# Multi-layer network: gated recurrences, convolution, pooling, attention and feed-forward blocks

A Trainium2 kernel in Tile, and a series of changes to it. Each change is traced through the code, then its result is given.

The kernel runs 512 tokens of width 1024 through a chain of mixer, cross-attention and feed-forward stages, with the residual held in four SBUF tiles `self.r`. Weights are loaded by `chunk` through tag `raw`, split into a high and a low part in tag `w`, and multiplied by three matmuls per product in `mm3`. Accumulators come from `bank` (tag `mm`) and short-lived PSUM tiles from `xbank` (tag `aux`), while activations live in the shared tag `big`. The two recurrences go through `recur`, where `staged` runs `advance` for token tile t + 1 before `readout` for token tile t. No semaphore is written by hand: the framework derives the waits between accesses to a tile from the reads and writes of that tile and hands out slots per tag in the order of the code.

## The inputs

The reference program's inputs, by name, type and shape:

~~~text
x: float32 [1, 512, 1024]
mem: float32 [1, 256, 1024]
lb_param: float32 [3, 512]
mem_ln_g: float32 [1024]
mem_ln_b: float32 [1024]
ab_w_in: float32 [1, 1024, 3072]
hg_norm_g: float32 [1, 512]
cv_w: float32 [1, 31, 1, 512]
cv_b: float32 [1, 512]
cv_ln_g: float32 [1, 512]
cv_ln_b: float32 [1, 512]
ab_w_out: float32 [1, 1024, 1024]
pool_w: float32 [1, 4, 256, 256]
pool_scale: float32 [1, 1024]
ln_mix_g: float32 [2, 1024]
ln_mix_b: float32 [2, 1024]
xa_wq: float32 [2, 1024, 1024]
xa_wk: float32 [2, 1024, 1024]
xa_wv: float32 [2, 1024, 1024]
xa_wo: float32 [2, 1024, 1024]
ln_xa_g: float32 [2, 1024]
ln_xa_b: float32 [2, 1024]
ffn_wg: float32 [2, 1024, 2816]
ffn_wu: float32 [2, 1024, 2816]
ffn_wd: float32 [2, 2816, 1024]
ln_ffn_g: float32 [2, 1024]
ln_ffn_b: float32 [2, 1024]
a_w_in_2: float32 [1, 1024, 3088]
a_w_gk2_2: float32 [1, 16, 512]
a_b_gk_2: float32 [1, 512]
a_onorm_2: float32 [1, 256]
a_w_out_2: float32 [1, 1024, 1024]
kv_norm_2: float32 [1024]
w_kv_2: float32 [1024, 256]
b_w_q_2: float32 [1, 1024, 1024]
b_sinks_2: float32 [1, 16]
b_w_out_2: float32 [1, 1024, 1024]
rel_table_2: float32 [32, 16]
ln_mix_2: float32 [2, 1024]
ln_mlp_2: float32 [2, 1024]
w_up_2: float32 [2, 1024, 4096]
w_down_2: float32 [2, 4096, 1024]
ln_final_2: float32 [1024]
~~~

## The kernel

This version passes the check below. Parts that the changes do not touch are left out, as marked.

~~~python
from contextlib import ExitStack, contextmanager
import numpy as np
import concourse.bass as bass
import concourse.bacc as bacc
import concourse.tile as tile
from concourse import mybir
from concourse.bass_utils import run_bass_kernel_spmd
F32 = mybir.dt.float32
F32R = mybir.dt.float32r
I32 = mybir.dt.int32
AF = mybir.ActivationFunctionType
ALU = mybir.AluOpType
AX = mybir.AxisListType
ALPHA = 4.0 ** 0.25
LN_EPS = 1e-5
RMS_EPS = 1e-6
HG_SCALE_KEYS = 128
D_FF = 2816
IDENT = 0
TRI = 128
REV = 256
POOLR = 384
NCONST = 448
TRI_B = 448
REV_B = 576
NSHAPE = 704
EACH = ((0,), (1,), (2,), (3,))
HALVES = ((0, 1), (2, 3))
BIAS_W = 384
def shape_constants():
    c = np.zeros((128, NSHAPE), np.float32)
    i = np.arange(128)
    c[:, IDENT:IDENT + 128] = np.eye(128)
    for size, tri, rev in ((32, TRI, REV), (64, TRI_B, REV_B)):
        same = (i[:, None] // size) == (i[None, :] // size)
        c[:, tri:tri + 128] = same & (i[:, None] <= i[None, :])
        c[:, rev:rev + 128] = same & (i[:, None] > i[None, :])
    for g, w in enumerate((2, 4, 8, 16)):
        c[:, POOLR + 16 * g:POOLR + 16 * g + 16] = 1.0 / np.minimum(np.arange(1, 17), w)
    return c
# ... lines 41 to 51 left out
class Net:
    def __init__(self, tc, a, ctx):
        self.tc, self.nc, self.a = tc, tc.nc, a
        pool = lambda name, bufs, **kw: ctx.enter_context(tc.tile_pool(name=name, bufs=bufs, **kw))
# ... lines 56 to 65 left out
        self.consts = self.const.tile([128, NCONST], F32, name="consts")
        nc.sync.dma_start(self.consts, a["consts"][:, :NCONST])
        self.ident = self.consts[:, IDENT:IDENT + 128]
        self.gains_T = self.const.tile([128, 40], F32, name="gains_T")
        self.half = self.const.tile([128, 8], F32, name="half")
        nc.gpsimd.memset(self.half, -0.5)
        self.r = []
        for t in range(4):
            self.r.append(self.const.tile([128, 1024], F32, name=f"r{t}"))
            nc.sync.dma_start(self.r[t], a["x"][0, t * 128:(t + 1) * 128, :])
            if t == 1:
                self.first = self.chunk(a["ab_w_in"][0], 2560)
    @contextmanager
    def later(self, by):
        p = self.tc.cur_priority
        self.tc.cur_priority = p + by
        yield
        self.tc.cur_priority = p
    def nm(self, s):
        self.n += 1
        return f"{s}_{self.n}"
    def slot(self, shape, dt=F32, name="s"):
        return self.big.tile(shape, dt, tag="big", name=self.nm(name))
    def wt(self, shape, tag, dt=F32, bufs=2):
        return self.work.tile(shape, dt, tag=tag, name=self.nm(tag), bufs=bufs)
    def st(self, shape, tag):
        if len(shape) == 3:
            return self.small.tile(shape, F32, tag="bn", name=self.nm(tag), bufs=4)
        t = self.small.tile([128, 8], F32, tag="st", name=self.nm(tag), bufs=16)
        return t[:, :shape[1]]
    def bank(self, shape):
        return self.mm.tile(shape, F32, tag="mm", name=self.nm("mm"))
    def xbank(self, shape):
        return self.aux.tile(shape, F32, tag="aux", name=self.nm("aux"))
    def bload(self, dst, ap):
        self.nc.sync.dma_start(dst, ap.unsqueeze(0).broadcast_to(list(dst.shape)))
    def bcast(self, ap, tag, width):
        t = self.work.tile([128, width], F32, tag=tag, name=self.nm(tag), bufs=2)
        self.bload(t, ap)
        return t
    def bslot(self, ap):
        t = self.slot([128, 1024], name="gain")
        self.bload(t, ap)
        return t
    def tmp(self):
        return self.wt([128, 512], "tmp", bufs=3)
    def split(self, hi, lo, src):
        self.nc.scalar.activation(hi, src, AF.Copy)
        self.nc.vector.tensor_tensor(lo, src, hi.bitcast(F32), ALU.subtract)
    def chunk(self, W, c0, w=512, k0=0, nk=8, ahead=150, gain=None):
        nc = self.nc
        units = []
        with self.tc.high_priority(offset=ahead):
            for k in range(k0, k0 + nk, 2):
                raw = self.rawp.tile([128, 2, w], F32, tag="raw", name=self.nm("raw"))
                nc.sync.dma_start(
                    raw, W[k * 128:(k + 2) * 128, c0:c0 + w].rearrange("(k p) c -> p k c", p=128))
                u = self.wp.tile([128, 2, 2, w], F32R, tag="w", name=self.nm("w"))
                if gain is None:
                    self.split(u[:, 0], u[:, 1], raw)
                else:
                    for i in range(2):
                        g = gain[:, k + i:k + i + 1]
                        nc.scalar.activation(u[:, 0, i], raw[:, i], AF.Identity, scale=g)
                        nc.vector.scalar_tensor_tensor(u[:, 1, i], raw[:, i], g, u[:, 0, i].bitcast(F32),
                                                       ALU.mult, ALU.subtract)
                units.append(u)
        return units
    def mm3(self, ps, lh, ll, rh, rl, start, stop):
        nc = self.nc
        nc.tensor.matmul(ps, lh, rh, start=start, stop=False)
        nc.tensor.matmul(ps, lh, rl, start=False, stop=False)
        nc.tensor.matmul(ps, ll, rh, start=False, stop=stop)
    def lin_a(self, xT, W, c0, evac, w=512, halves=False, width=512, **kw):
        units = kw.pop("units", None) or self.chunk(W, c0, w, **kw)
        nf = w // 128
        spans = [(0, width // 2), (width // 2, width)] if halves else [(0, width)]
        for t0, t1 in spans:
            ps = [self.bank([128, t1 - t0]) for _ in range(nf)]
            for k in range(8):
                u = units[k // 2]
                xh, xl = xT(k)
                for f in range(nf):
                    sl = slice(f * 128, f * 128 + 128)
                    self.mm3(ps[f], u[:, 0, k % 2, sl], u[:, 1, k % 2, sl],
                             xh[:, t0:t1], xl[:, t0:t1], k == 0, k == 7)
            for f in range(nf):
                evac(f, ps[f], t0, t1)
    def mm_b(self, ps, tiles, xT, units, ks, nk):
        for k in ks:
            u = units[k // 2]
            xh, xl = xT(k)
            for i, t in enumerate(tiles):
                tk = slice(t * 128, t * 128 + 128)
                self.mm3(ps[i], xh[:, tk], xl[:, tk], u[:, 0, k % 2], u[:, 1, k % 2], k == 0, k == nk - 1)
    def lin_b(self, xT, W, c0, evac, w=512, k0=0, nk=8, groups=((0, 1, 2, 3),), **kw):
        units = self.chunk(W, c0, w, k0, nk, **kw)
        for tiles in groups:
            ps = [self.bank([128, w]) for _ in tiles]
            self.mm_b(ps, tiles, xT, units, range(nk), nk)
            for i, t in enumerate(tiles):
                evac(t, ps[i])
    def pair_view(self, hi, lo):
        return lambda k: (hi[k // 4][:, k % 4, :], lo[k // 4][:, k % 4, :])
    def new_xT(self, name="xT", n=2):
        hi = [self.slot([128, 4, 512], F32R, name + "h") for _ in range(n)]
        lo = [self.slot([128, 4, 512], F32R, name + "l") for _ in range(n)]
        return hi, lo
    def transpose4(self, src):
        ps = self.xbank([128, 4, 128])
        for j in range(4):
            self.nc.tensor.transpose(ps[:, j, :], src[:, j * 128:j * 128 + 128], self.ident)
        return ps
    def to_T(self, src, hi, lo, t, half):
        ps = self.transpose4(src)
        tk = slice(t * 128, t * 128 + 128)
        self.split(hi[half][:, :, tk], lo[half][:, :, tk], ps)
    def rstd(self, var, out, eps, scale=None):
        nc = self.nc
        n = out.shape[-1]
        if scale is None:
            nc.gpsimd.tensor_scalar(out, var, eps, None, ALU.add)
        else:
            nc.gpsimd.tensor_scalar(out, var, scale, eps, ALU.mult, ALU.add)
        nc.gpsimd.tensor_tensor(out, out, self.half[:, :n], ALU.pow)
    def ln_stats(self, parts, eps=LN_EPS):
        nc = self.nc
        st = self.st([128, len(parts), 6], "bn")
        for i, p in enumerate(parts):
            nc.vector.bn_stats(st[:, i, :], p)
        mv = self.st([128, 2], "mv")
        nc.vector.bn_aggr(mv, st)
        rs = self.st([128, 1], "rs")
        self.rstd(mv[:, 1:2], rs, eps)
        return mv, rs
    def ln_tile(self, x, g, b, dst=None):
        nc = self.nc
        dst = x if dst is None else dst
        mv, rs = self.ln_stats([x[:, :512], x[:, 512:]])
        nc.vector.scalar_tensor_tensor(dst, x, mv[:, 0:1], g, ALU.subtract, ALU.mult)
        nc.vector.scalar_tensor_tensor(dst, dst, rs[:, 0:1], b, ALU.mult, ALU.add)
    def resid(self, t, ps, c0, first=False):
        r = self.r[t][:, c0:c0 + 512]
        if first:
            self.nc.vector.scalar_tensor_tensor(r, r, ALPHA, ps, ALU.mult, ALU.add)
        else:
            self.nc.vector.tensor_tensor(r, r, ps, ALU.add)
    def hgrn_mixer(self):
        nc, a = self.nc, self.a
        W = a["ab_w_in"][0]
# ... lines 216 to 231 left out
        acc = self.slot([128, 4, 512], name="acc")
        def ev_gate(f, ps, t0, t1):
            nc.scalar.activation(u[:, f, t0:t1], ps, AF.Sigmoid)
        def ev_a(f, ps, t0, t1):
            nc.vector.tensor_tensor(u[:, f, t0:t1], u[:, f, t0:t1], ps, ALU.mult)
        self.lin_a(xT, W, 2560, ev_gate, halves=True, units=self.first)
# ... lines 238 to 251 left out
        lf = self.slot([128, 4, 512], name="lf")
        kt = self.slot([128, 4, 512], name="kt")
        ke = self.slot([128, 4, 512], name="ke")
        def ev_f(t, ps):
            nc.scalar.activation(lf[:, t], ps, AF.Sigmoid)
            nc.scalar.activation(kt[:, t], ps, AF.Sigmoid, scale=-1.0)
            nc.vector.tensor_tensor(lf[:, t], lf[:, t], om, ALU.mult)
            nc.vector.tensor_tensor(lf[:, t], lf[:, t], lb, ALU.add)
            nc.vector.tensor_tensor(kt[:, t], kt[:, t], om, ALU.mult)
        self.lin_b(xT, W, 512, ev_f)
        v = self.slot([128, 4, 512], name="v")
        self.lin_b(xT, W, 1024, lambda t, ps: nc.scalar.activation(v[:, t], ps, AF.Copy))
        nc.scalar.activation(lf, lf, AF.Ln)
        with self.later(3000):
            self.conv(u, acc, cwT)
        qt = self.slot([128, 4, 512], name="qt")
        dec = pack2[:, 3, 256:320].rearrange("p (t h c) -> p t h c", t=4, h=4)
        for t in range(4):
            self.cums(t, lf[:, t], kt[:, t], ke[:, t], qt[:, t], dec[:, t], TRI, REV, 32)
        self.lin_b(xT, W, 0, lambda t, ps: nc.vector.tensor_tensor(qt[:, t], qt[:, t], ps, ALU.mult))
        self.kv_k(0, mT)
        self.kv_v(0, mT)
        g = self.slot([128, 4, 512], name="g")
        self.bload(hg, a["hg_norm_g"][0])
        def ev_g(t, ps):
            nc.scalar.activation(g[:, t], ps, AF.Silu)
            nc.gpsimd.tensor_tensor(g[:, t], g[:, t], hg, ALU.mult)
        self.masked = [pack2[:, i, :].rearrange("p (h t) -> p h t", h=4) for i in range(2)]
        nc.gpsimd.memset(pack2[:, 0:2, :], 0.0)
        col = lambda x: lambda t, h: x[:, t, h * 128:h * 128 + 128]
        self.recur(qt, kt, ke, col(v), dec, TRI, 32, 128, col(qt))
        self.lin_b(xT, W, 1536, ev_g)
        yh, yl = self.new_xT("yT")
        for t in range(4):
            nc.gpsimd.tensor_tensor(qt[:, t], qt[:, t], g[:, t], ALU.mult)
            self.to_T(qt[:, t, :], yh, yl, t, 0)
        self.bload(cg, a["cv_ln_g"][0])
        self.bload(cb, a["cv_ln_b"][0])
        for t in range(4):
            ps = self.xbank([128, 4, 128])
            for f in range(4):
# ... lines 293 to 302 left out
        Wo = a["ab_w_out"][0]
        self.lin_b(yT, Wo, 0, lambda t, ps: self.resid(t, ps, 0, True))
        self.lin_b(yT, Wo, 512, self.tail(512, True, (lg, lb_), self.next_split()), groups=EACH)
    def gains(self, name, l):
        return self.bcast(self.a[name + "_g"][l], "w4k", 1024), self.bcast(self.a[name + "_b"][l], "w4k", 1024)
    def tail(self, c0, first, norm, nxt):
        def ev(t, ps):
            self.resid(t, ps, c0, first)
            if norm is not None:
                self.ln_tile(self.r[t], *norm)
            nxt(t)
        return ev
    def next_split(self):
        hi, lo = self.hi, self.lo = self.new_xT()
        def nxt(t):
            for half in range(2):
                self.to_T(self.r[t][:, half * 512:half * 512 + 512], hi, lo, t, half)
        return nxt
    def next_raw(self):
        self.xraw = [self.slot([128, 4, 512], name="xraw") for _ in range(2)]
        def nxt(t):
            for half in range(2):
                ps = self.transpose4(self.r[t][:, half * 512:half * 512 + 512])
                self.nc.scalar.activation(self.xraw[half][:, :, t * 128:t * 128 + 128], ps, AF.Copy)
        return nxt
    def rms_scale(self, t):
        ss = self.st([128, 1], "ss1")
        sq = self.zbuf()
        self.nc.scalar.activation(sq, self.r[t], AF.Square, accum_out=ss)
        rs = self.st([128, 1], "rs")
        self.rstd(ss, rs, RMS_EPS, 1.0 / 1024)
        return rs, sq
    def zbuf(self):
        return self.slot([128, 1024], name="z")
    def load_gains(self):
        nc, a = self.nc, self.a
        rows = self.tmp()[:40, :128]
        for i, g in enumerate((a["ln_mix_2"][0], a["ln_mix_2"][1], a["ln_mlp_2"][0], a["ln_mlp_2"][1], a["kv_norm_2"])):
            nc.gpsimd.dma_start(rows[8 * i:8 * i + 8, :], g.rearrange("(k p) -> k p", p=128))
        ps = self.xbank([128, 40])
        nc.tensor.transpose(ps, rows, self.ident[:40, :40])
        nc.scalar.activation(self.gains_T, ps, AF.Copy)
    def gain(self, i):
        return self.gains_T[:, 8 * i:8 * i + 8]
    def next_unit(self):
        hi, lo = self.hi, self.lo = self.new_xT()
        def nxt(t):
            rs, z = self.rms_scale(t)
            self.nc.scalar.activation(z, self.r[t], AF.Identity, scale=rs)
            for half in range(2):
                self.to_T(z[:, half * 512:half * 512 + 512], hi, lo, t, half)
        return nxt
    def next_out(self, g, out):
        def nxt(t):
            rs, z = self.rms_scale(t)
            self.nc.vector.scalar_tensor_tensor(z, self.r[t], rs, g, ALU.mult, ALU.mult)
            self.nc.sync.dma_start(out[0, t * 128:(t + 1) * 128, :], z)
        return nxt
    def conv(self, u, acc, cwT):
        nc = self.nc
        for lag in range(31):
            for f in range(4):
# ... lines 365 to 369 left out
                elif f == 3:
                    p = self.wt([128, 512], "conv", bufs=1)[:, lag:]
                    nc.scalar.activation(p, src, AF.Identity, scale=col)
                    nc.gpsimd.tensor_tensor(dst, dst, p, ALU.add)
                else:
                    nc.vector.scalar_tensor_tensor(dst, src, col, dst, ALU.mult, ALU.add)
    def cums(self, t, lf, kt, ke, qt, dec, tri, rev, size, scale=1.0):
        nc = self.nc
        pb = self.xbank([128, 512])
        nc.tensor.matmul(pb, self.consts[:, tri:tri + 128], lf, start=True, stop=True)
        pr = self.xbank([128, 512])
        nc.tensor.matmul(pr, self.consts[:, rev:rev + 128], lf, start=True, stop=True)
        nc.scalar.activation(qt, pb, AF.Exp, scale=scale)
        nc.scalar.activation(ke, pr, AF.Exp, scale=scale)
        nc.vector.tensor_tensor(ke, ke, kt, ALU.mult)
        nc.scalar.activation(lf, pb, AF.Exp, scale=-scale)
        nc.vector.tensor_tensor(kt, kt, lf, ALU.mult)
        pd = self.transpose4(qt)
        nc.vector.tensor_copy(dec, pd[:, :, size - 1::size])
    def recur(self, qt, kt, ke, vh, dec, tri, size, dv, out):
        states = {}
        def intra(t):
            states[t] = self.advance(t, qt, kt, ke, vh, dec, states.get(t - 1), tri, size, dv)
            return states[t]
        self.staged(range(4), intra, lambda t, got: self.readout(t, got, states.get(t - 1), vh, size, dv, out))
    def advance(self, t, qt, kt, ke, vh, dec, before, tri, size, dv):
        nc = self.nc
        nch = 128 // size
        ps = self.transpose4(qt[:, t, :])
        qT = self.tmp().rearrange("p (h t) -> p h t", h=4)
        nc.scalar.activation(qT, ps, AF.Copy)
        ps = self.transpose4(kt[:, t, :])
        kT = self.tmp().rearrange("p (h t) -> p h t", h=4)
        nc.scalar.activation(kT, ps, AF.Copy)
        sc = self.xbank([128, 4, 128])
        for h in range(4):
            nc.tensor.matmul(sc[:, h, :], kT[:, h, :], qT[:, h, :], start=True, stop=True)
        P = self.masked[t % 2]
        mask = self.consts[:, tri:tri + 128].bitcast(I32).unsqueeze(1).broadcast_to([128, 4, 128])
        nc.vector.copy_predicated(P, mask, sc)
        new = self.slot([128, nch, 4, dv], name="S")
        per = 512 // dv
        for c in range(nch):
            rows = slice(c * size, c * size + size)
            for h0 in range(0, 4, per):
                d = self.xbank([128, per, dv])
                for h in range(h0, h0 + per):
                    nc.tensor.matmul(d[:, h - h0, :], ke[rows, t, h * 128:h * 128 + 128], vh(t, h)[rows, :],
                                     start=True, stop=True)
                for h in range(h0, h0 + per):
                    p = new[:, c - 1, h, :] if c else None if before is None else before[0][:, nch - 1, h, :]
                    if p is None:
                        nc.vector.tensor_copy(new[:, c, h, :], d[:, h - h0, :])
                    else:
                        nc.vector.scalar_tensor_tensor(new[:, c, h, :], p, dec[:, t, h, c:c + 1], d[:, h - h0, :],
                                                       ALU.mult, ALU.add)
        return new, qT, P
    def readout(self, t, got, before, vh, size, dv, out):
        nc = self.nc
        nch = 128 // size
        per = 512 // dv
        new, qT, P = got
        if before is None:
            zero = self.wt([128, 512], "conv", bufs=1)[:, :dv]
            nc.gpsimd.memset(zero, 0.0)
        for h0 in range(0, 4, per):
            po = self.bank([128, per, dv])
            for h in range(h0, h0 + per):
                o = po[:, h - h0, :]
                starts = [zero if before is None else before[0][:, nch - 1, h, :]]
                starts += [new[:, c, h, :] for c in range(nch - 1)]
                nc.tensor.matmul(o, P[:, h, :], vh(t, h), start=True, stop=False)
                for c in range(nch):
                    rows = slice(c * size, c * size + size)
                    nc.tensor.matmul(o[rows, :], qT[:, h, rows], starts[c], start=False, stop=True)
            ss = self.st([128, per], "ss")
            sq = self.wt([128, 512], "conv", bufs=1)[:, :dv]
            for h in range(h0, h0 + per):
                nc.scalar.activation(sq, po[:, h - h0, :], AF.Square, accum_out=ss[:, h - h0:h - h0 + 1])
            rs = self.st([128, per], "rso")
            self.rstd(ss, rs, RMS_EPS, 1.0 / dv)
            for h in range(h0, h0 + per):
                nc.scalar.activation(out(t, h), po[:, h - h0, :], AF.Identity, scale=rs[:, h - h0:h - h0 + 1])
    def mem_norm(self):
        nc, a = self.nc, self.a
        g = self.bcast(a["mem_ln_g"], "w4k", 1024)
        b = self.bcast(a["mem_ln_b"], "w4k", 1024)
        m = self.slot([128, 2, 1024], name="mem")
        nc.sync.dma_start(m, a["mem"][0].rearrange("(t p) c -> p t c", p=128))
        memT = self.slot([128, 8, 256], name="memT")
        for t in range(2):
            self.ln_tile(m[:, t, :], g, b)
            for half in range(2):
                ps = self.transpose4(m[:, t, half * 512:half * 512 + 512])
                nc.scalar.activation(memT[:, half * 4:half * 4 + 4, t * 128:t * 128 + 128], ps, AF.Copy)
        nc.sync.dma_start(a["memT"], memT)
        return memT
    def mem_T(self, l):
# ... lines 468 to 474 left out
        ml = self.slot([128, 8, 256], F32R, "ml")
        self.split(mh, ml, memT)
        return lambda k: (mh[:, k, :], ml[:, k, :])
    def kv_k(self, l, mT):
        K = self.K = self.slot([128, 8, 256], name="K")
        for c in range(2):
            self.lin_a(mT, self.a["xa_wk"][l], c * 512, lambda f, ps, t0, t1: self.nc.scalar.activation(
                K[:, c * 4 + f, :], ps, AF.Copy), width=256)
    def kv_v(self, l, mT):
        V = self.V = self.slot([128, 2, 1024], name="V")
        for c in range(2):
            self.lin_b(mT, self.a["xa_wv"][l], c * 512, lambda t, ps: self.nc.scalar.activation(
                V[:, t, c * 512:c * 512 + 512], ps, AF.Copy), groups=((0, 1),))
    def cross(self, l):
        nc, a = self.nc, self.a
        xT = self.pair_view(self.hi, self.lo)
        qh, ql = self.new_xT("q")
        Kh = self.slot([128, 8, 256], F32R, "Kh")
        Kl = self.slot([128, 8, 256], F32R, "Kl")
        Vh = self.slot([128, 2, 1024], F32R, "Vh")
        Vl = self.slot([128, 2, 1024], F32R, "Vl")
        self.split(Kh, Kl, self.K)
        self.split(Vh, Vl, self.V)
        def q_proj(c):
            def ev_q(f, ps, t0, t1):
                self.split(qh[c][:, f, t0:t1], ql[c][:, f, t0:t1], ps)
            self.lin_a(xT, a["xa_wq"][l], c * 512, ev_q, halves=(c == 0))
        def probs(c):
            ph = self.slot([128, 2, 2, 512], F32R, "ph")
            pl = self.slot([128, 2, 2, 512], F32R, "pl")
            def soft(t):
                tk = slice(t * 128, t * 128 + 128)
                sc = self.xbank([128, 2, 256])
                for j in range(2):
                    for d in range(2):
                        self.mm3(sc[:, j, :], qh[c][:, 2 * j + d, tk], ql[c][:, 2 * j + d, tk],
                                 Kh[:, 4 * c + 2 * j + d, :], Kl[:, 4 * c + 2 * j + d, :], d == 0, d == 1)
                mx = self.st([128, 2], "mx")
                nc.vector.reduce_max(mx, sc, axis=AX.X)
                nc.vector.tensor_scalar(mx, mx, -1.0 / 16, None, ALU.mult)
                e = self.tmp().rearrange("p (j m) -> p j m", j=2)
                sm = self.st([128, 2], "sm")
                for j in range(2):
                    nc.scalar.activation(e[:, j, :], sc[:, j, :], AF.Exp, bias=mx[:, j:j + 1], scale=1.0 / 16,
                                         accum_out=sm[:, j:j + 1])
                nc.vector.reciprocal(sm, sm)
                for j in range(2):
                    nc.vector.tensor_scalar(e[:, j, :], e[:, j, :], sm[:, j:j + 1], None, ALU.mult)
                return e
            def turn(t, e):
                tk = slice(t * 128, t * 128 + 128)
                ps = self.transpose4(e.rearrange("p a b -> p (a b)"))
                self.split(ph[:, :, :, tk], pl[:, :, :, tk], ps.rearrange("p (j m) t -> p j m t", j=2))
            self.staged(range(4), soft, turn)
            return ph, pl
        oh, ol = [None] * 2, [None] * 2
        def apply(c, ph, pl):
            oh[c] = self.slot([128, 4, 512], F32R, "oh")
            ol[c] = self.slot([128, 4, 512], F32R, "ol")
            for j in range(2):
                for d in range(2):
                    ps = self.bank([128, 512])
                    col = slice((2 * c + j) * 256 + d * 128, (2 * c + j) * 256 + d * 128 + 128)
                    for mt in range(2):
                        self.mm3(ps, Vh[:, mt, col], Vl[:, mt, col], ph[:, j, mt, :], pl[:, j, mt, :],
                                 mt == 0, mt == 1)
                    self.split(oh[c][:, 2 * j + d, :], ol[c][:, 2 * j + d, :], ps)
        q_proj(0)
        p0 = probs(0)
        q_proj(1)
        p1 = probs(1)
        apply(0, *p0)
        self.out_proj(a["xa_wo"][l], oh, ol, lambda: apply(1, *p1), True, self.gains("ln_xa", l), self.next_split)
    def staged(self, units, first, second):
        prev = None
        for u in units:
            got = first(u)
            if prev is not None:
                second(*prev)
            prev = (u, got)
        second(*prev)
    def out_proj(self, W, oh, ol, between, first, norm, nxt):
        oT = self.pair_view(oh, ol)
        units = self.chunk(W, 0)
        ps = [self.bank([128, 512]) for _ in range(4)]
        self.mm_b(ps, range(4), oT, units, range(4), 8)
        between()
        self.mm_b(ps, range(4), oT, units, range(4, 8), 8)
        for t in range(4):
            self.resid(t, ps[t], 0, first)
        self.lin_b(oT, W, 512, self.tail(512, first, norm, nxt()), groups=EACH)
    def pool_mixer(self):
        nc, a = self.nc, self.a
# ... lines 568 to 588 left out
        with self.tc.high_priority(offset=150):
            for g in range(4):
                raw = self.rawp.tile([128, 2, 256], F32, tag="raw", name=self.nm("raw"))
                nc.sync.dma_start(raw, a["pool_w"][0, g].rearrange("(k p) c -> p k c", p=128))
                u = self.wp.tile([128, 2, 2, 256], F32R, tag="w", name=self.nm("w"))
# ... lines 594 to 614 left out
    def ffn(self, l, nxt):
# ... lines 616 to 619 left out
        for b0, bw in ((0, 1024), (1024, 1024), (2048, 768)):
            nch = -(-bw // 512)
            hh, hl = self.new_xT("hid", nch)
            for c in range(nch):
                w = min(512, bw - c * 512)
                sg = self.slot([128, 4, 512], name="sg")
                self.lin_a(xT, a["ffn_wg"][l], b0 + c * 512,
                           lambda f, ps, t0, t1: nc.scalar.activation(sg[:, f, t0:t1], ps, AF.Silu),
                           w=w, halves=(first and c == 0))
                def ev_up(f, ps, t0, t1):
                    s = sg[:, f, t0:t1]
                    nc.vector.tensor_tensor(s, s, ps, ALU.mult)
                    self.split(hh[c][:, f, t0:t1], hl[c][:, f, t0:t1], s)
# ... lines 633 to 647 left out
    def gla_prepare(self):
        nc, a = self.nc, self.a
        W = a["a_w_in_2"][0]
# ... lines 651 to 654 left out
        raw = self.rawp.tile([128, 8, 16], F32, tag="raw", name=self.nm("raw"))
        nc.gpsimd.dma_start(raw, W[:, 3072:3088].rearrange("(k p) c -> p k c", p=128))
        wz = self.slot([128, 2, 8, 128], F32R, "wz")
        nc.gpsimd.memset(wz.bitcast(F32), 0.0)
        g0 = self.gain(0).unsqueeze(2).broadcast_to([128, 8, 16])
        nc.vector.tensor_tensor(raw, raw, g0, ALU.mult)
        self.split(wz[:, 0, :, :16], wz[:, 1, :, :16], raw)
        nc.gpsimd.memset(wg, 0.0)
        nc.gpsimd.memset(glT, 1.0)
        nc.gpsimd.dma_start(wg[0:16, :], a["a_w_gk2_2"][0])
        nc.gpsimd.dma_start(wg[16:17, :], a["a_b_gk_2"])
        nc.gpsimd.memset(pack[:, 0:2, :], 0.0)
        self.pre = pack, wg, glT, wz
    def gla(self):
        nc, a = self.nc, self.a
        W = a["a_w_in_2"][0]
        xT = self.pair_view(self.hi, self.lo)
        g0 = self.gain(0)
        pack, wg, glT, wz = self.pre
        for t0 in (0, 256):
            ps = self.bank([128, 256])
            for k in range(8):
                xh, xl = xT(k)
                self.mm3(ps, wz[:, 0, k], wz[:, 1, k], xh[:, t0:t0 + 256], xl[:, t0:t0 + 256], k == 0, k == 7)
            nc.scalar.activation(glT[:16, t0:t0 + 256], ps[:16, :], AF.Copy)
        lf = self.slot([128, 4, 512], name="lf")
        for t in range(4):
            ps = self.xbank([128, 512])
            nc.tensor.matmul(ps, glT[:, t * 128:t * 128 + 128], wg, start=True, stop=True)
            e = self.tmp()
            nc.scalar.activation(e, ps, AF.Abs)
            nc.scalar.activation(e, e, AF.Exp, scale=-1.0)
            nc.scalar.activation(e, e, AF.Ln, bias=1.0)
            nc.vector.scalar_tensor_tensor(lf[:, t], ps, 0.0, e, ALU.min, ALU.subtract)
        kt = self.slot([128, 4, 512], name="kt")
        ke = self.slot([128, 4, 512], name="ke")
        qt = self.slot([128, 4, 512], name="qt")
        dec = self.consts[:, POOLR:POOLR + 32].rearrange("p (t h c) -> p t h c", t=4, h=4)
        self.lin_b(xT, W, gain=g0, c0=512, evac=lambda t, ps: nc.scalar.activation(kt[:, t], ps, AF.Copy), groups=HALVES)
        for t in range(4):
            self.cums(t, lf[:, t], kt[:, t], ke[:, t], qt[:, t], dec[:, t], TRI, REV, 64, scale=1.0 / 16)
        self.lin_b(xT, W, gain=g0, c0=0, evac=lambda t, ps: nc.vector.scalar_tensor_tensor(
            qt[:, t], ps, 128.0 ** -0.5, qt[:, t], ALU.mult, ALU.mult))
        v = [self.slot([128, 4, 512], name="v") for _ in range(2)]
        for c in range(2):
            self.lin_b(xT, W, gain=g0, c0=1024 + 512 * c, evac=lambda t, ps: nc.scalar.activation(v[c][:, t], ps, AF.Copy))
        on = self.bcast(a["a_onorm_2"][0], "w4k", 256)
        self.masked = [pack[:, i, :].rearrange("p (h t) -> p h t", h=4) for i in range(2)]
        vh = lambda t, h: v[h // 2][:, t, (h % 2) * 256:(h % 2) * 256 + 256]
        self.recur(qt, kt, ke, vh, dec, TRI, 64, 256, vh)
        g = [self.slot([128, 4, 512], name="g") for _ in range(2)]
        for c in range(2):
            def ev_g(t, ps):
                nc.scalar.activation(g[c][:, t], ps, AF.Silu)
                gv = g[c][:, t].rearrange("p (h d) -> p h d", h=2)
                nc.gpsimd.tensor_tensor(gv, gv, on.unsqueeze(1).broadcast_to([128, 2, 256]), ALU.mult)
            self.lin_b(xT, W, gain=g0, c0=2048 + 512 * c, evac=ev_g)
        yh, yl = self.new_xT("yT")
        for c in range(2):
            for t in range(4):
                nc.gpsimd.tensor_tensor(v[c][:, t], v[c][:, t], g[c][:, t], ALU.mult)
                self.to_T(v[c][:, t], yh, yl, t, c)
        yT = self.pair_view(yh, yl)
        Wo = a["a_w_out_2"][0]
        self.lin_b(yT, Wo, 0, lambda t, ps: self.resid(t, ps, 0))
        self.lin_b(yT, Wo, 512, self.tail(512, False, None, self.next_unit()), groups=EACH)
    def mlp(self, l, nxt):
        nc, a = self.nc, self.a
        xT = self.pair_view(self.hi, self.lo)
        for b in range(4):
            hh, hl = self.new_xT("hid")
            for c in range(2):
                def ev_up(f, ps, t0, t1):
                    u = self.tmp()[:, :t1 - t0]
                    nc.scalar.activation(u, ps, AF.Relu)
                    nc.vector.tensor_tensor(u, u, u, ALU.mult)
                    self.split(hh[c][:, f, t0:t1], hl[c][:, f, t0:t1], u)
                self.lin_a(xT, a["w_up_2"][l], b * 1024 + c * 512, ev_up, halves=(b == 0 and c == 0),
                           gain=self.gain(2 + l))
            hT = self.pair_view(hh, hl)
            kw = dict(k0=b * 8, nk=8)
            self.lin_b(hT, a["w_down_2"][l], 0, lambda t, ps: self.resid(t, ps, 0), **kw)
            if b == 3:
                self.lin_b(hT, a["w_down_2"][l], 512, self.tail(512, False, None, nxt()), groups=EACH, **kw)
            else:
                self.lin_b(hT, a["w_down_2"][l], 512, lambda t, ps: self.resid(t, ps, 512), **kw)
    def rel_bias(self):
        nc, a = self.nc, self.a
        tab = self.tmp()
        nc.gpsimd.memset(tab[:64, :16], -1e30)
        nc.gpsimd.dma_start(tab[:32, :16], a["rel_table_2"])
        oh = tab[:33, 128:128 + BIAS_W]
        nc.gpsimd.dma_start(oh, a["onehot"])
        ps = self.xbank([16, BIAS_W])
# ... lines 749 to 753 left out
    def swa(self):
        nc, a = self.nc, self.a
        xT = self.pair_view(self.hi, self.lo)
        free = self.consts[:, TRI:TRI + 48]
        gk, gq = self.gain(4), self.gain(1)
        sink, nsink = (free[:, i:i + 16].rearrange("p (j e i) -> p j e i", j=2, e=2) for i in (16, 32))
        for j in range(2):
# ... lines 761 to 763 left out
        kd = self.slot([128, 4, 2, 2, 64], name="kd")
        vz = [self.slot([128, 4, 2, 192], F32R, "vz") for _ in range(2)]
        for z in vz:
            nc.gpsimd.memset(z.bitcast(F32), 0.0)
        def ev_kv(t, ps):
            pk = ps[:, 0:128].rearrange("p (j d) -> p j d", j=2)
            for e in range(2):
                nc.scalar.activation(kd[:, t, :, e, :], pk, AF.Copy)
            self.split(vz[0][:, t, :, 64:128], vz[1][:, t, :, 64:128],
                       ps[:, 128:256].rearrange("p (j d) -> p j d", j=2))
        self.lin_b(xT, a["w_kv_2"], 0, ev_kv, w=256, groups=HALVES, gain=gk)
        K = self.slot([128, 2, 2, 512], F32R, "K")
        for j in range(2):
            ps = self.xbank([128, 4, 128])
            for t in range(4):
                nc.tensor.transpose(ps[:, t, :], kd[:, t, j].rearrange("p e d -> p (e d)"), self.ident)
            self.split(K[:, j, 0, :], K[:, j, 1, :], ps.rearrange("p t q -> p (t q)"))
        qh, ql = [None] * 2, [None] * 2
        oh, ol = [None] * 2, [None] * 2
        def q_proj(j):
            qh[j] = self.slot([128, 4, 512], F32R, "qh")
            ql[j] = self.slot([128, 4, 512], F32R, "ql")
            self.lin_a(xT, a["b_w_q_2"][0], 512 * j, lambda f, ps, t0, t1: self.split(
                qh[j][:, f, t0:t1], ql[j][:, f, t0:t1], ps), gain=gq)
        def attend(j):
            bias = self.load_bias(j)
            oh[j] = self.slot([128, 4, 512], F32R, "oh")
            ol[j] = self.slot([128, 4, 512], F32R, "ol")
            self.swa_heads(j, qh[j], ql[j], K, vz, bias, sink, nsink, oh[j], ol[j])
        self.ring = [self.slot([128, 2, 2, 4, 128], F32R, "pT") for _ in range(2)]
        q_proj(0)
        attend(0)
        q_proj(1)
        with self.later(-60):
            attend(1)
        Wo = a["b_w_out_2"][0]
        self.out_proj(Wo, oh, ol, lambda: None, False, None, self.next_unit)
    def load_bias(self, j):
        rep = self.a["rep"]
        bias = self.slot([128, 2, 4, 256], name="bias")
        for e in range(2):
            src = bass.AP(rep.tensor, rep.offset + (8 * j + e) * 128 * BIAS_W + 127,
                          [[BIAS_W - 1, 128], [2 * 128 * BIAS_W, 4], [1, 256]])
            self.nc.gpsimd.dma_start(bias[:, e], src)
        return bias
    def swa_heads(self, j, qh, ql, K, vz, bias, sink, nsink, oh, ol):
        nc = self.nc
        po = {}
        def keys(t):
            k0 = max(t - 1, 0) * 128
            return (k0, 0, 256) if t else (k0, 128, 128)
        def soft(u):
            t, e = u
            tk = slice(t * 128, t * 128 + 128)
            k0, off, n = keys(t)
            rows = slice(64 * e, 64 * e + 64)
            s = self.wt([128, 4, 256], "w4k", bufs=2)
            for i in range(0, 4, 2):
                ps = self.xbank([128, 2, 256])
                for d in range(2):
                    self.mm3(ps[:, d, :], qh[rows, i + d, tk], ql[rows, i + d, tk],
                             K[rows, j, 0, k0:k0 + 256], K[rows, j, 1, k0:k0 + 256], True, True)
                nc.vector.scalar_tensor_tensor(s[:, i:i + 2, :n], ps[:, :, :n], 0.125,
                                               bias[:, e, i:i + 2, off:off + n], ALU.mult, ALU.add)
            mx = self.st([128, 4], "mx4")
            nc.vector.reduce_max(mx, s[:, :, :n], axis=AX.X)
            nc.vector.scalar_tensor_tensor(mx, mx, -1.0, nsink[:, j, e], ALU.mult, ALU.min)
            sm = self.st([128, 4], "sm4")
            for h in range(4):
                nc.scalar.activation(s[:, h, :n], s[:, h, :n], AF.Exp, bias=mx[:, h:h + 1],
                                     accum_out=sm[:, h:h + 1])
            nc.vector.tensor_tensor(mx, mx, sink[:, j, e], ALU.add)
            nc.scalar.activation(mx, mx, AF.Exp)
            nc.vector.tensor_tensor(sm, sm, mx, ALU.add)
            nc.vector.reciprocal(sm, sm)
            for h in range(4):
                nc.vector.tensor_scalar(s[:, h, :n], s[:, h, :n], sm[:, h:h + 1], None, ALU.mult)
            return s
        def apply(u, s):
            t, e = u
            tk = slice(t * 128, t * 128 + 128)
            k0, off, n = keys(t)
            nk = n // 128
            p = self.ring[e]
            for kt in range(nk):
                ps = self.xbank([128, 4, 128])
                for i in range(4):
                    nc.tensor.transpose(ps[:, i, :], s[:, i, kt * 128:kt * 128 + 128], self.ident)
                self.split(p[:, 0, kt], p[:, 1, kt], ps)
            if e == 0:
                po[t] = self.bank([128, 4, 128])
            c = slice(64, 192) if e == 0 else slice(0, 128)
            for kt in range(nk):
                kb = k0 // 128 + kt
                self.mm3(po[t], vz[0][:, kb, j, c], vz[1][:, kb, j, c], p[:, 0, kt], p[:, 1, kt],
                         kt == 0 and e == 0, kt == nk - 1 and e == 1)
            if e == 1:
                self.split(oh[:, :, tk], ol[:, :, tk], po[t])
        self.staged([(t, e) for t in range(4) for e in range(2)], soft, apply)
def body(tc, a, out, stop=None):
    nc = tc.nc
    a = dict(a)
    a["rv"] = nc.dram_tensor("rv", (16, BIAS_W), F32, kind="Internal").ap()
    a["rep"] = nc.dram_tensor("rep", (16, 128, BIAS_W), F32, kind="Internal").ap()
    a["memT"] = nc.dram_tensor("memT", (128, 8, 256), F32, kind="Internal").ap()
    with ExitStack() as ctx:
        net = Net(tc, a, ctx)
        def dump():
            for t in range(4):
                nc.sync.dma_start(out[0, t * 128:(t + 1) * 128, :], net.r[t])
        net.hgrn_mixer()
        if stop == "mix0":
            return dump()
        net.cross(0)
        if stop == "xa0":
            return dump()
        net.ffn(0, net.next_raw)
        if stop == "ffn0":
            return dump()
        net.kv_k(1, net.mT)
        net.load_gains()
        net.pool_mixer()
        if stop == "mix1":
            return dump()
        net.cross(1)
        if stop == "xa1":
            return dump()
        net.ffn(1, net.next_unit)
        if stop == "ffn1":
            return dump()
        net.gla()
        if stop == "gla":
            return dump()
        net.mlp(0, net.next_unit)
        if stop == "mlp0":
            return dump()
        net.rel_bias()
        net.swa()
        if stop == "swa":
            return dump()
        net.mlp(1, lambda: net.next_out(net.bslot(a["ln_final_2"]), out))
_INS = [
# ... lines 906 to 911 left out
def kernel(**inputs):
# ... lines 913 to 916 left out
    aps = {name: nc.dram_tensor(f"in_{name}", v.shape, mybir.dt.from_np(v.dtype), kind="ExternalInput").ap()
           for name, v in arrays.items()}
    out = nc.dram_tensor("out_y", (1, 512, 1024), F32, kind="ExternalOutput").ap()
# ... lines 920 to 924 left out
~~~

## The check

Each version is built for the chip and then run in the instruction-level simulator with its race detector on. The run must end, and the outputs must be finite and agree with the reference within bounds. A version can fail by a data race (a PSUM bank conflict among them), a semaphore race, a deadlock, NaN or inf, wrong values, a read of memory that it has not written, or a refusal by the build. The simulator fills memory that was never written with NaN and refuses most reads of bytes that still belong to an earlier tile. Tile gives a tile its slot at its first write; tiles of one tag take their slots in the order in which the code first writes them, while other ready work may be reordered; a deadlock over slots is found when the kernel is built.

## Change 1, to the kernel above

This one passes the check and is taken as given; some later changes start from it.

~~~diff
--- before.py
+++ after.py
@@ -388,10 +388,11 @@
         nc.vector.tensor_copy(dec, pd[:, :, size - 1::size])
     def recur(self, qt, kt, ke, vh, dec, tri, size, dv, out):
         states = {}
+        po = self.bank([128, 512 // dv, dv])
         def intra(t):
             states[t] = self.advance(t, qt, kt, ke, vh, dec, states.get(t - 1), tri, size, dv)
             return states[t]
-        self.staged(range(4), intra, lambda t, got: self.readout(t, got, states.get(t - 1), vh, size, dv, out))
+        self.staged(range(4), intra, lambda t, got: self.readout(t, got, states.get(t - 1), vh, size, dv, out, po))
     def advance(self, t, qt, kt, ke, vh, dec, before, tri, size, dv):
         nc = self.nc
         nch = 128 // size
@@ -424,16 +425,15 @@
                         nc.vector.scalar_tensor_tensor(new[:, c, h, :], p, dec[:, t, h, c:c + 1], d[:, h - h0, :],
                                                        ALU.mult, ALU.add)
         return new, qT, P
-    def readout(self, t, got, before, vh, size, dv, out):
+    def readout(self, t, got, before, vh, size, dv, out, po):
         nc = self.nc
         nch = 128 // size
         per = 512 // dv
         new, qT, P = got
         if before is None:
-            zero = self.wt([128, 512], "conv", bufs=1)[:, :dv]
+            zero = self.wt([128, 256], "w4k", bufs=2)[:, :dv]
             nc.gpsimd.memset(zero, 0.0)
         for h0 in range(0, 4, per):
-            po = self.bank([128, per, dv])
             for h in range(h0, h0 + per):
                 o = po[:, h - h0, :]
                 starts = [zero if before is None else before[0][:, nch - 1, h, :]]
@@ -808,7 +808,7 @@
         return bias
     def swa_heads(self, j, qh, ql, K, vz, bias, sink, nsink, oh, ol):
         nc = self.nc
-        po = {}
+        po = self.bank([128, 4, 128])
         def keys(t):
             k0 = max(t - 1, 0) * 128
             return (k0, 0, 256) if t else (k0, 128, 128)
@@ -850,15 +850,13 @@
                 for i in range(4):
                     nc.tensor.transpose(ps[:, i, :], s[:, i, kt * 128:kt * 128 + 128], self.ident)
                 self.split(p[:, 0, kt], p[:, 1, kt], ps)
-            if e == 0:
-                po[t] = self.bank([128, 4, 128])
             c = slice(64, 192) if e == 0 else slice(0, 128)
             for kt in range(nk):
                 kb = k0 // 128 + kt
-                self.mm3(po[t], vz[0][:, kb, j, c], vz[1][:, kb, j, c], p[:, 0, kt], p[:, 1, kt],
+                self.mm3(po, vz[0][:, kb, j, c], vz[1][:, kb, j, c], p[:, 0, kt], p[:, 1, kt],
                          kt == 0 and e == 0, kt == nk - 1 and e == 1)
             if e == 1:
-                self.split(oh[:, :, tk], ol[:, :, tk], po[t])
+                self.split(oh[:, :, tk], ol[:, :, tk], po)
         self.staged([(t, e) for t in range(4) for e in range(2)], soft, apply)
 def body(tc, a, out, stop=None):
     nc = tc.nc
~~~

## Change 2, on top of change 1

~~~diff
--- before.py
+++ after.py
@@ -431,7 +431,7 @@
         per = 512 // dv
         new, qT, P = got
         if before is None:
-            zero = self.wt([128, 256], "w4k", bufs=2)[:, :dv]
+            zero = self.wt([128, 512], "conv", bufs=1)[:, :dv]
             nc.gpsimd.memset(zero, 0.0)
         for h0 in range(0, 4, per):
             for h in range(h0, h0 + per):
~~~

The change allocates `zero` in `readout` from the single-buffer tag `conv`, which `sq` also uses, instead of from `w4k`. Two things are to be checked: whether the last matmul reading `zero` can run without waiting for the first write of `sq`, and whether the second `h0` pass can start in the shared `po` without waiting on work that needs the `conv` slot.

Tag `conv` has `bufs=1`, and both `zero` and `sq` now belong to it. With `dv = 128`, `per` is 4, so there is one pass and every read of `zero` precedes the first Square. In `gla`, `dv = 256` gives `per = 2` and passes `h0 = 0` and `h0 = 2`. At `t = 0` every `h` uses `zero` as `starts[0]`, so its last reader is the matmul for `h = 3`, in the second pass.

The second pass writes the same `po`. Its first `start=True` matmul must wait until the first pass's `AF.Square` has read `po`. That Square writes `sq`, which needs the one `conv` slot. `zero` holds it until the `h = 3` matmul, which comes after that `start=True` matmul. The circle is closed: Square, slot, `zero`, second pass, Square.

`readout` for `t = 0` therefore never ends and its `qT` keeps a `tmp` slot. With `qT` of `t = 1` and `t = 2`, all three are held, and `kT` of `t = 2` waits as well. The build finds the deadlock.

Verdict: it deadlocks.

Result: the version deadlocked.

~~~text
DeadlockException: Deadlock detected!
Tile conv_1356_10869 (needed by I-10870, InstActivation from kernel.py::448) is waiting for a slot of tag 'conv' of pool 'work' (bufs=1); all of that tag's slots are held by conv_1354_10860.
Tile tmp_1364_10904 (needed by I-10905, InstActivation from kernel.py::404) is waiting for a slot of tag 'tmp' of pool 'work' (bufs=3); all of that tag's slots are held by tmp_1335_10783, tmp_1345_10824, tmp_1362_10897.
Tile mm_1421_11230 (needed by I-11234, InstMatmult from kernel.py::136) is waiting for a slot of tag 'mm' of pool 'mm' (bufs=5); all of that tag's slots are held by mm_1333_10777, mm_1409_11094, mm_1410_11095, mm_1411_11096, mm_1412_11097.
[cut]
~~~

## Change 3, on top of change 1

~~~diff
--- before.py
+++ after.py
@@ -74,7 +74,7 @@
             self.r.append(self.const.tile([128, 1024], F32, name=f"r{t}"))
             nc.sync.dma_start(self.r[t], a["x"][0, t * 128:(t + 1) * 128, :])
             if t == 1:
-                self.first = self.chunk(a["ab_w_in"][0], 2560)
+                self.first = self.chunk(a["ab_w_in"][0], 2560, ahead=0)
     @contextmanager
     def later(self, by):
         p = self.tc.cur_priority
@@ -280,7 +280,7 @@
         nc.gpsimd.memset(pack2[:, 0:2, :], 0.0)
         col = lambda x: lambda t, h: x[:, t, h * 128:h * 128 + 128]
         self.recur(qt, kt, ke, col(v), dec, TRI, 32, 128, col(qt))
-        self.lin_b(xT, W, 1536, ev_g)
+        self.lin_b(xT, W, 1536, ev_g, ahead=700)
         yh, yl = self.new_xT("yT")
         for t in range(4):
             nc.gpsimd.tensor_tensor(qt[:, t], qt[:, t], g[:, t], ALU.mult)
@@ -493,12 +493,10 @@
         Kl = self.slot([128, 8, 256], F32R, "Kl")
         Vh = self.slot([128, 2, 1024], F32R, "Vh")
         Vl = self.slot([128, 2, 1024], F32R, "Vl")
-        self.split(Kh, Kl, self.K)
-        self.split(Vh, Vl, self.V)
         def q_proj(c):
             def ev_q(f, ps, t0, t1):
                 self.split(qh[c][:, f, t0:t1], ql[c][:, f, t0:t1], ps)
-            self.lin_a(xT, a["xa_wq"][l], c * 512, ev_q, halves=(c == 0))
+            self.lin_a(xT, a["xa_wq"][l], c * 512, ev_q, halves=(c == 0), ahead=150 + 300 * c)
         def probs(c):
             ph = self.slot([128, 2, 2, 512], F32R, "ph")
             pl = self.slot([128, 2, 2, 512], F32R, "pl")
@@ -540,6 +538,8 @@
                                  mt == 0, mt == 1)
                     self.split(oh[c][:, 2 * j + d, :], ol[c][:, 2 * j + d, :], ps)
         q_proj(0)
+        self.split(Kh, Kl, self.K)
+        self.split(Vh, Vl, self.V)
         p0 = probs(0)
         q_proj(1)
         p1 = probs(1)
@@ -708,7 +708,7 @@
                 nc.scalar.activation(g[c][:, t], ps, AF.Silu)
                 gv = g[c][:, t].rearrange("p (h d) -> p h d", h=2)
                 nc.gpsimd.tensor_tensor(gv, gv, on.unsqueeze(1).broadcast_to([128, 2, 256]), ALU.mult)
-            self.lin_b(xT, W, gain=g0, c0=2048 + 512 * c, evac=ev_g)
+            self.lin_b(xT, W, gain=g0, c0=2048 + 512 * c, evac=ev_g, ahead=700)
         yh, yl = self.new_xT("yT")
         for c in range(2):
             for t in range(4):
@@ -784,7 +784,7 @@
             qh[j] = self.slot([128, 4, 512], F32R, "qh")
             ql[j] = self.slot([128, 4, 512], F32R, "ql")
             self.lin_a(xT, a["b_w_q_2"][0], 512 * j, lambda f, ps, t0, t1: self.split(
-                qh[j][:, f, t0:t1], ql[j][:, f, t0:t1], ps), gain=gq)
+                qh[j][:, f, t0:t1], ql[j][:, f, t0:t1], ps), gain=gq, ahead=150 + 900 * j)
         def attend(j):
             bias = self.load_bias(j)
             oh[j] = self.slot([128, 4, 512], F32R, "oh")
~~~

The change sets new `ahead` values for several weight loads and moves the splits of `self.K` and `self.V` in `cross` to after `q_proj(0)`. Two things are to be checked: whether `Kh`, `Kl`, `Vh` and `Vl` find `big` slots when first written after `qh[0]` and `ql[0]`, and whether chunks given a larger `ahead` still get `raw` and `w` slots without a circular wait.

In the version it starts from, the first write of `qh[0]` and `ql[0]` finds `Kh`, `Kl`, `Vh`, `Vl` and the four tiles of `self.hi` and `self.lo` live. The last four cannot have been read out, since the two projections fill twelve accumulators and PSUM has eight banks. So `big` offers ten slots there. Now `qh[0]` and `ql[0]` join `self.K`, `self.V` and those four, which makes eight; `Kh` and `Kl` make ten. `self.K` then leaves and `Vh` makes ten again. If `Vl` must wait, `q_proj(1)`'s matmuls still run on `hi`, `lo`, weights and banks that `q_proj(0)` emptied, and they free four slots.

`ahead` reaches only `high_priority(offset=ahead)`, which ranks ready work. Tiles of `raw` and `w` are still first written in code order. A `raw` waits for an earlier split, that split for a `w` slot, and that slot for matmuls of an earlier chunk. `recur`, `probs(0)` and `attend(0)`, which the loads overtake, write neither tag. Every wait points backwards, so no circle forms.

Verdict: it passes the check.

Result: the version passed the check.

## Change 4, to the kernel above

~~~diff
--- before.py
+++ after.py
@@ -690,16 +690,17 @@
         ke = self.slot([128, 4, 512], name="ke")
         qt = self.slot([128, 4, 512], name="qt")
         dec = self.consts[:, POOLR:POOLR + 32].rearrange("p (t h c) -> p t h c", t=4, h=4)
-        self.lin_b(xT, W, gain=g0, c0=512, evac=lambda t, ps: nc.scalar.activation(kt[:, t], ps, AF.Copy), groups=HALVES)
+        self.lin_b(xT, W, 512, lambda t, ps: nc.scalar.activation(kt[:, t], ps, AF.Copy), groups=HALVES)
         for t in range(4):
             self.cums(t, lf[:, t], kt[:, t], ke[:, t], qt[:, t], dec[:, t], TRI, REV, 64, scale=1.0 / 16)
-        self.lin_b(xT, W, gain=g0, c0=0, evac=lambda t, ps: nc.vector.scalar_tensor_tensor(
+        self.lin_b(xT, W, 0, lambda t, ps: nc.vector.scalar_tensor_tensor(
             qt[:, t], ps, 128.0 ** -0.5, qt[:, t], ALU.mult, ALU.mult))
         v = [self.slot([128, 4, 512], name="v") for _ in range(2)]
         for c in range(2):
-            self.lin_b(xT, W, gain=g0, c0=1024 + 512 * c, evac=lambda t, ps: nc.scalar.activation(v[c][:, t], ps, AF.Copy))
+            self.lin_b(xT, W, 1024 + 512 * c, lambda t, ps: nc.scalar.activation(v[c][:, t], ps, AF.Copy))
         on = self.bcast(a["a_onorm_2"][0], "w4k", 256)
         self.masked = [pack[:, i, :].rearrange("p (h t) -> p h t", h=4) for i in range(2)]
+        nc.gpsimd.memset(pack[:, 0:2, :], 0.0)
         vh = lambda t, h: v[h // 2][:, t, (h % 2) * 256:(h % 2) * 256 + 256]
         self.recur(qt, kt, ke, vh, dec, TRI, 64, 256, vh)
         g = [self.slot([128, 4, 512], name="g") for _ in range(2)]
@@ -708,7 +709,7 @@
                 nc.scalar.activation(g[c][:, t], ps, AF.Silu)
                 gv = g[c][:, t].rearrange("p (h d) -> p h d", h=2)
                 nc.gpsimd.tensor_tensor(gv, gv, on.unsqueeze(1).broadcast_to([128, 2, 256]), ALU.mult)
-            self.lin_b(xT, W, gain=g0, c0=2048 + 512 * c, evac=ev_g)
+            self.lin_b(xT, W, 2048 + 512 * c, ev_g)
         yh, yl = self.new_xT("yT")
         for c in range(2):
             for t in range(4):
~~~

The change drops `gain=g0` from the q, k, v and g projections in `gla` and adds a memset of `pack[:, 0:2, :]` before `recur`. Two things are to be checked: whether those projections still receive the `ln_mix_2` gain that `next_unit` leaves out of `xT`, and whether the memset precedes every `copy_predicated` into `self.masked` and touches no other live part of `pack`.

`next_unit` builds `xT` from `z`, written by `nc.scalar.activation(z, self.r[t], AF.Identity, scale=rs)`. That is the residual times its RMS factor, with no gain. The gain enters only through the weights: with `gain` given, `chunk` multiplies row block `k + i` by `gain[:, k + i:k + i + 1]`, and with `gain is None` it calls `self.split` on the raw weights. `g0` is `self.gain(0)`, which holds `ln_mix_2[0]`. Without it the k, q, v and g projections contract an input that lacks its factor on each of 1024 channels. The factor sits inside the sum, so the RMS scaling in `readout` cannot restore it. `gla_prepare` still multiplies `raw` by `g0`, so the gate path alone keeps it.

The added memset covers `pack[:, 0:2, :]`, exactly the two views in `self.masked`. It is traced before `recur`, so every `nc.vector.copy_predicated(P, mask, sc)` waits for it, and other indices of `pack` are untouched. It is harmless. The missing gain makes `gla` add wrong values to `self.r`, and the output is wrong.

Verdict: it gives wrong values.

Result: the version gave wrong values.

~~~text
output 0 (1, 512, 1024): relative error 1.013e-01 (under 2e-2 is asked for); farthest at (0, 244, 728): 1.0829107761383057 for 7.137398719787598
~~~

## Change 5, on top of change 1

~~~diff
--- before.py
+++ after.py
@@ -431,9 +431,10 @@
         per = 512 // dv
         new, qT, P = got
         if before is None:
-            zero = self.wt([128, 256], "w4k", bufs=2)[:, :dv]
+            zero = self.wt([128, 512], "conv", bufs=1)[:, :dv]
             nc.gpsimd.memset(zero, 0.0)
         for h0 in range(0, 4, per):
+            po = self.bank([128, per, dv])
             for h in range(h0, h0 + per):
                 o = po[:, h - h0, :]
                 starts = [zero if before is None else before[0][:, nch - 1, h, :]]
~~~

The change allocates `po` inside the `h0` loop of `readout`, shadowing the parameter, and puts `zero` back in the single-buffer tag `conv`. Two things are to be checked: whether all matmuls reading `zero` can finish before `sq` needs the `conv` slot, including those of a second `h0` pass, and whether the never-written `po` from `recur` leaves enough `mm` slots for the inner ones.

At `t = 0` in `gla`, `dv = 256` gives two passes, and `zero` is `starts[0]` for `h = 0` to `3`. Its last reader is in the pass `h0 = 2`. `po = self.bank([128, per, dv])` now rebinds the name in each pass, so the second pass's `start=True` matmul writes another tile and has no dependence on the first pass's Squares. The inputs of that pass are `P`, `qT`, `new`, `zero` and `vh(t, h)` for `h = 2, 3`, which lies in `v[1]`. The first pass's `AF.Identity` writes only `v[0]`. None of these needs `conv`, so all reads of `zero` complete, its slot is released, and the two `sq` tiles take it in turn. With `dv = 128` there is a single pass.

The `po` made in `recur` is never written, so it takes no slot. At `t = 0` two inner banks are live together. `lin_b` accumulates into four banks at once over all `k`, so `mm` has at least four slots. The banks written before, those of the v projection, are emptied into `v[c]` by `AF.Copy` without `recur`. Both inner banks get their slots.

Verdict: it passes the check.

Result: the version passed the check.

## Change 6, on top of change 3

~~~diff
--- before.py
+++ after.py
@@ -493,6 +493,8 @@
         Kl = self.slot([128, 8, 256], F32R, "Kl")
         Vh = self.slot([128, 2, 1024], F32R, "Vh")
         Vl = self.slot([128, 2, 1024], F32R, "Vl")
+        self.split(Kh, Kl, self.K)
+        self.split(Vh, Vl, self.V)
         def q_proj(c):
             def ev_q(f, ps, t0, t1):
                 self.split(qh[c][:, f, t0:t1], ql[c][:, f, t0:t1], ps)
~~~

The change adds splits of `self.K` and `self.V` before `q_proj(0)` in `cross`, while those after it stay. Two things are to be checked: whether the `big` slots suffice while `self.K`, `self.V`, all four split tiles and `qh[0]`, `ql[0]` are live together, and whether the second writes of `Kh`, `Kl`, `Vh` and `Vl` are ordered before every matmul that reads them.

In `swa`, the first write of `oh[1]` and `ol[1]` comes at `t = 0`. Until then the single `po` holds back the `mm3` calls of `t = 1`, and the splits of `t = 2` into `self.ring` wait for those. Their four transposed tiles fill `aux`, which has at most four of the eight PSUM banks because `lin_a` needs four. So the last unit waits, and `qh[1]`, `ql[1]`, `bias`, `K`, two `vz` and two `self.ring` tiles are still needed. `out_proj` still needs `oh[0]` and `ol[0]`. That is twelve tiles, so `big` has at least twelve slots. In `cross`, `self.K`, `self.V`, the four split tiles and the four of `self.hi` and `self.lo` make ten, and `qh[0]` and `ql[0]` make twelve. The second splits take no new slot and read nothing from `q_proj(0)`, so the release of `self.K` and `self.V` never waits for `qh[0]`.

The second activation into `Kh` follows the first one and the first subtraction that reads `Kh`; both dependences are tracked on the tile. `q_proj(0)` reads `xT` and weights only. The `mm3` calls on `Kh`, `Kl` in `soft` and on `Vh`, `Vl` in `apply` are traced after the second splits and wait for them. The sources are the same, so the rewritten values are equal.

Verdict: it passes the check.

Result: the version passed the check.
